# A change to a kernel

A Trainium2 kernel in Tile. Each change is traced through the code before it is run; then its result is given, and at the end why.

## The inputs

From the reference program:

~~~python
D_MODEL = 2048
BATCH = 1
SEQ = 256
DEPTH = 2
N_A_LAYERS = DEPTH // 2
N_B_LAYERS = DEPTH - N_A_LAYERS
SSM_GROUP = 16
SSM_GROUPS = D_MODEL // SSM_GROUP
SSM_STATE = 64
SCAN_CHUNK = 128
HEAD_DIM = 128
N_HEADS = D_MODEL // HEAD_DIM
DILATION_CFG = ((128, 1), (512, 4), (2048, 16))
N_GROUPS = len(DILATION_CFG)
ATTN_BLOCK = 128
D_FF = -(-8 * D_MODEL // (3 * 256)) * 256
EPS = 1e-6
kernel_name = 'yoco_s5_dilated_window_hybrid'
_drawn_inputs = setup_inputs
def setup_inputs(seed: int = 0) -> dict:
    key = jax.random.key(seed)
    ks = jax.random.split(key, 24)
    f32 = jnp.float32
    d = D_MODEL
    qkv_w = N_HEADS * HEAD_DIM
    nrm = lambda k, shape, scale: jax.random.normal(k, shape, f32) * scale
    n_idx = jnp.arange(SSM_STATE, dtype=f32)
    x = jax.random.normal(ks[0], (BATCH, SEQ, d), f32)
    mix_norm = 1.0 + nrm(ks[1], (DEPTH, d), 0.02)
    ffn_norm = 1.0 + nrm(ks[2], (DEPTH, d), 0.02)
    ssm_a_re = -0.5 + nrm(ks[3], (N_A_LAYERS, SSM_GROUPS, SSM_STATE), 0.01)
    ssm_a_im = math.pi * n_idx + nrm(ks[4], (N_A_LAYERS, SSM_GROUPS, SSM_STATE), 0.01)
    ssm_log_dt = jax.random.uniform(ks[5], (N_A_LAYERS, SSM_GROUPS), f32, math.log(1e-3), math.log(1e-1))
    ssm_b_re = nrm(ks[6], (N_A_LAYERS, SSM_GROUPS, SSM_STATE, SSM_GROUP), SSM_GROUP ** -0.5)
    ssm_b_im = nrm(ks[7], (N_A_LAYERS, SSM_GROUPS, SSM_STATE, SSM_GROUP), SSM_GROUP ** -0.5)
    ssm_c_re = nrm(ks[8], (N_A_LAYERS, SSM_GROUPS, SSM_GROUP, SSM_STATE), SSM_STATE ** -0.5)
    ssm_c_im = nrm(ks[9], (N_A_LAYERS, SSM_GROUPS, SSM_GROUP, SSM_STATE), SSM_STATE ** -0.5)
    ssm_d = nrm(ks[10], (N_A_LAYERS, d), 1.0)
    w_glu = nrm(ks[11], (N_A_LAYERS, d, 2 * d), d ** -0.5)
    kv_norm = 1.0 + nrm(ks[12], (d,), 0.02)
    w_kv = nrm(ks[13], (d, 2 * qkv_w), d ** -0.5)
    k_norm = 1.0 + nrm(ks[14], (HEAD_DIM,), 0.02)
    w_q = nrm(ks[15], (N_B_LAYERS, d, N_GROUPS * qkv_w), d ** -0.5)
    q_norm = 1.0 + nrm(ks[16], (N_B_LAYERS, N_GROUPS, HEAD_DIM), 0.02)
    w_o = nrm(ks[17], (N_B_LAYERS, qkv_w, d), qkv_w ** -0.5)
    w_gate_up = nrm(ks[18], (DEPTH, d, 2 * D_FF), d ** -0.5)
    w_down = nrm(ks[19], (DEPTH, D_FF, d), D_FF ** -0.5)
    return {'x': x, 'mix_norm': mix_norm, 'ffn_norm': ffn_norm,
            'ssm_a_re': ssm_a_re, 'ssm_a_im': ssm_a_im, 'ssm_log_dt': ssm_log_dt,
            'ssm_b_re': ssm_b_re, 'ssm_b_im': ssm_b_im, 'ssm_c_re': ssm_c_re, 'ssm_c_im': ssm_c_im,
            'ssm_d': ssm_d, 'w_glu': w_glu, 'kv_norm': kv_norm, 'w_kv': w_kv, 'k_norm': k_norm,
            'w_q': w_q, 'q_norm': q_norm, 'w_o': w_o, 'w_gate_up': w_gate_up, 'w_down': w_down}
def setup_inputs(seed=0):
    import zlib
    import numpy as np
    out = dict(_drawn_inputs(seed))
    spreads = {}
    factors = {'mix_norm': 5.224,
     'ffn_norm': 2.847,
     'ssm_a_re': 8.0,
     'kv_norm': 6.842,
     'k_norm': 8.0,
     'q_norm': 8.0}
    for name, (base, spread) in spreads.items():
        noise = np.random.default_rng([zlib.crc32(name.encode()), seed]).standard_normal(out[name].shape)
        drawn = base * np.exp(spread * noise) if base else spread * noise
        out[name] = jnp.asarray(drawn.astype(out[name].dtype))
    for name, factor in factors.items():
        out[name] = (out[name] * factor).astype(out[name].dtype)
    return out
~~~

## The kernel

This version passes the check below. Parts that the changes do not touch are left out, as marked.

~~~python
import itertools
import math
from contextlib import ExitStack
import numpy as np
import concourse.bacc as bacc
import concourse.bass as bass
import concourse.tile as tile
from concourse import bass_utils, mybir
from concourse._compat import with_exitstack
FP32 = mybir.dt.float32
F32R = mybir.dt.float32r
I32 = mybir.dt.int32
AF = mybir.ActivationFunctionType
ALU = mybir.AluOpType
AX = mybir.AxisListType
PSUM = bass.MemoryType.PSUM
P = 128
D = 2048
SEQ = 256
KT = 16
DFF = 5632
NF = DFF // 512
NH = 16
HD = 128
NG = 3
NR = 4
CL = 32
GI = 16
NS = 64
EPS = 1e-6
SM_SCALE = float(HD) ** -0.5
BIG = 1e30
MAGIC = 12582912.0
# ... lines 34 to 39 left out
SIN_C = [-1.66666666e-01, 8.33333133e-03, -1.98408945e-04, 2.75266386e-06, -2.39095852e-08]
COS_C = [-4.99999995e-01, 4.16666407e-02, -1.38884035e-03, 2.47618853e-05, -2.60770891e-07]
EXP_C = [1.0 / math.factorial(k) for k in range(8)]
NW = 8
WARM = 3
LEAD = 4
HALF1 = (0, 5, 1, 6, 2, 7, 4)
BSTEPS = (2, 2, 3)
class InOrder:
    def __init__(self, tc, engine):
        self.tc, self.engine = tc, engine
    def __getattr__(self, name):
        call = getattr(self.engine, name)
        return lambda *a, **k: self.tc.keep_in_program_order(call(*a, **k))
class Net:
    def __init__(self, ctx, tc, io):
        self.ctx, self.tc, self.nc, self.io = ctx, tc, tc.nc, io
        nc = self.nc
        self.const = ctx.enter_context(tc.tile_pool(name="const", bufs=1))
        self.xres = ctx.enter_context(tc.tile_pool(name="xres", bufs=2))
        self.act = ctx.enter_context(tc.tile_pool(name="act", bufs=6))
        self.ps_mm = ctx.enter_context(tc.tile_pool(name="ps_mm", bufs=4, space=PSUM))
        self.ps_tr = ctx.enter_context(tc.tile_pool(name="ps_tr", bufs=2, space=PSUM))
        self.ps_ms = ctx.enter_context(tc.tile_pool(name="ps_ms", bufs=2, space=PSUM))
        self.ident = self.const.tile([P, P], FP32, name="ident")
        self.mhalf = self.const.tile([P, 8], FP32, name="mhalf")
        nc.gpsimd.memset(self.mhalf, -0.5)
        self.now, self.todo = 0, {}
    def alloc_x(self):
        t = [self.xres.tile([P, 4, 512], FP32, name="xr", tag="xr") for _ in range(2)]
        self.x = [[t[th][:, nb] for nb in range(4)] for th in range(2)]
    def act_tile(self):
        return self.act.tile([P, 8, 2, SEQ], F32R, name="actt", tag="actt")
    def act_raw(self, shape):
        return self.act.tile(shape, FP32, name="actr", tag="actt")
    def open_weights(self):
        tc = self.tc
        self.wraw = self.ctx.enter_context(tc.tile_pool(name="wraw", bufs=3, side="right", reuse_waits="tile"))
        self.wsp = self.ctx.enter_context(tc.tile_pool(name="wsp", bufs=3, side="right", reuse_waits="tile"))
    def load_chunk(self, src, queue=None):
        raw = self.wraw.tile([P, 4, 512], FP32, name="raw")
        (queue or self.nc.sync).dma_start(out=raw, in_=src)
        return raw
    def split(self, raw, half, scalar=None, vector=None):
        r = raw[:, 2 * half:2 * half + 2]
        hi = self.wsp.tile([P, 2, 512], F32R, name="whi")
        lo = self.wsp.tile([P, 2, 512], F32R, name="wlo")
        (scalar or self.nc.scalar).copy(out=hi, in_=r)
        (vector or self.nc.vector).tensor_tensor(out=lo, in0=r, in1=hi.bitcast(FP32), op=ALU.subtract)
        return [(hi[:, k], lo[:, k]) for k in range(2)]
    def warm(self, n, src, tensor):
        ps = self.ps_tr.tile([P, P], FP32, name="tr")
        for _ in range(n):
            tensor.matmul(ps, lhsT=src, rhs=src, start=True, stop=True)
    def open_block(self, n, k0=0, ps=None):
        return [ps or [self.ps_mm.tile([P, 512], FP32, name="mm") for _ in range(2)], k0, n, k0]
    def products(self, blk, ws, lhs, tensor=None):
        ps, k, n, k0 = blk
        matmul = (tensor or self.nc.tensor).matmul
        for hi, lo in ws:
            a = lhs[k]
            for th in range(2):
                ts = slice(th * P, (th + 1) * P)
                matmul(ps[th], lhsT=a[:, 0, ts], rhs=hi, start=(k == k0), stop=False)
                matmul(ps[th], lhsT=a[:, 0, ts], rhs=lo, start=False, stop=False)
                matmul(ps[th], lhsT=a[:, 1, ts], rhs=hi, start=False, stop=(k == n - 1))
            k += 1
        blk[1] = k
    def feed(self, blk, src, lhs):
        raw = self.load_chunk(src)
        for ws in [self.split(raw, half) for half in range(2)]:
            self.products(blk, ws, lhs)
            for f in self.todo.pop(self.now, ()):
                f()
            self.now += 1
    def defer(self, n, f):
        self.todo.setdefault(self.now + n, []).append(f)
    def flush(self):
        for t in sorted(self.todo):
            for f in self.todo.pop(t):
                f()
    def block(self, srcs, lhs):
        blk = self.open_block(4 * len(srcs))
        for src in srcs:
            self.feed(blk, src, lhs)
        return blk[0]
    def residual(self, nb, ps, dst=None):
        nc = self.nc
        for th in range(2):
            nc.vector.tensor_tensor(out=(self.x[th][nb] if dst is None else dst[th]),
                                    in0=self.x[th][nb], in1=ps[th], op=ALU.add)
    def stats_begin(self):
        self.ss = [self.const.tile([P, 4], FP32, name=f"ss{th}", tag=f"ss{th}", bufs=2) for th in range(2)]
    def stats(self, work, nb):
        nc = self.nc
        for th in range(2):
            junk = work.tile([P, 512], FP32, name="junk")
            nc.scalar.activation(out=junk, in_=self.x[th][nb], func=AF.Square,
                                 accum_out=self.ss[th][:, nb:nb + 1])
    def stats_end(self):
        nc = self.nc
        rs = []
        for th in range(2):
            m = self.const.tile([P, 1], FP32, name=f"m{th}", tag=f"m{th}", bufs=2)
            r = self.const.tile([P, 1], FP32, name=f"r{th}", tag=f"r{th}", bufs=2)
            nc.vector.tensor_reduce(out=m, in_=self.ss[th], axis=AX.X, op=ALU.add)
            nc.vector.tensor_scalar(out=m, in0=m, scalar1=1.0 / D, scalar2=EPS, op0=ALU.mult, op1=ALU.add)
            nc.gpsimd.tensor_tensor(out=r, in0=m, in1=self.mhalf[:, 0:1], op=ALU.pow)
            rs.append(r)
        return rs
    def xT_part(self, nb, sets):
        nc = self.nc
        for kp in range(2):
            ps = self.ps_tr.tile([P, 2, SEQ], FP32, name="tr")
# ... lines 154 to 165 left out
    def new_lhs(self):
        t = [self.act_tile() for _ in range(2)]
        return [t[k // 8][:, k % 8] for k in range(KT)]
    def gain_tile(self, name):
        t = self.const.tile([P, KT], FP32, name=name)
        self.nc.sync.dma_start(out=t, in_=self.io[name])
        return t
    def s5_glu(self):
        tc, nc, io = self.tc, self.nc, self.io
        carry = tc.alloc_tile_pool(name="s5carry", bufs=1)
        late = tc.alloc_tile_pool(name="s5late", bufs=1)
        early = tc.alloc_tile_pool(name="s5early", bufs=1, side="right")
        V = nc.vector
        T, A, G, W, S = (InOrder(tc, e) for e in (nc.tensor, nc.scalar, nc.gpsimd, nc.vector, nc.sync))
        xc = self.act_raw([P, 32, 2, 4, GI])
        spp = early.tile([P, 3, 64], FP32, name="spp")
        nc.sync.dma_start(out=spp, in_=io["sp"])
        for q in range(2):
            nc.sync.dma_start(out=xc[:, 16 * q:16 * q + 16], in_=io["x_c"][:, 16 * q:16 * q + 16])
        ds = late.tile([P, 2, 64], FP32, name="ds")
        dmask = late.tile([P, GI], FP32, name="dmask")
        A.dma_start(out=ds, in_=io["dsk"])
        A.dma_start(out=dmask, in_=io["dmask"])
        junk = early.tile([P, 1], FP32, name="junk1")
        A.activation(out=junk, in_=self.mhalf[:, 0:1], func=AF.Square)
        pairs = early.tile([P, P], FP32, name="pairs")
        nc.sync.dma_start(out=pairs, in_=io["pairs"])
        bt = early.tile([P, 2, 64, GI], FP32, name="bt")
        gb = early.tile([P, 64, GI], FP32, name="gb")
        nc.sync.dma_start(out=gb, in_=io["gain_b"])
        for q in range(2):
            nc.sync.dma_start(out=bt[:, :, 32 * q:32 * q + 32], in_=io["b"][:, :, 32 * q:32 * q + 32])
        masks = late.tile([P, 2], FP32, name="masks")
        nc.sync.dma_start(out=masks, in_=io["masks"])
        nc.sync.dma_start(out=self.ident, in_=io["ident"])
        ct = self.xres.tile([P, 2, 64, GI], FP32, name="ct", tag="xr")
        nc.sync.dma_start(out=ct, in_=io["c"])
        zero = late.tile([P, 4 * 16 * GI], FP32, name="fpr")
        def tl(nm, n=64, dt=FP32, tag=None):
            return early.tile([P, n], dt, name=nm, **({"tag": tag} if tag else {}))
        def ts(out, i, s1, s2, o0, o1=None):
            if o1 is None:
                V.tensor_scalar(out=out, in0=i, scalar1=s1, scalar2=None, op0=o0)
            else:
                V.tensor_scalar(out=out, in0=i, scalar1=s1, scalar2=s2, op0=o0, op1=o1)
        def stt(out, i, s, j, o0, o1):
            V.scalar_tensor_tensor(out=out, in0=i, scalar=s, in1=j, op0=o0, op1=o1)
        def tt(out, i, j, o, eng=None):
            (eng or V).tensor_tensor(out=out, in0=i, in1=j, op=o)
        def run(*its):
            its = list(its)
            while its:
                for it in list(its):
                    op = next(it, None)
                    if op is None:
                        its.remove(it)
                    else:
                        op()
        def exp(out, x, nm):
            t, n, e = tl(nm + "t", tag="et"), tl(nm + "n", tag="en"), tl(nm + "e", 64, I32, "ee")
            ts(x, x, -87.0, 88.0, ALU.max, ALU.min)
            ts(t, x, LOG2E, MAGIC, ALU.mult, ALU.add)
            ts(n, t, -MAGIC, None, ALU.add)
            stt(x, n, -LN2_HI, x, ALU.mult, ALU.add)
            stt(x, n, -LN2_LO, x, ALU.mult, ALU.add)
            ts(e, n, float(2 ** 23), float(127 * 2 ** 23), ALU.mult, ALU.add)
            ts(t, x, EXP_C[7], None, ALU.mult)
            for k in range(6, 0, -1):
                stt(t, t, EXP_C[k], x, ALU.add, ALU.mult)
            stt(out, t, 1.0, e.bitcast(FP32), ALU.add, ALU.mult)
# ... lines 236 to 245 left out
        dsm = late.tile([P, GI, 64], FP32, name="dsm")
        def d_skip():
            for o in range(GI):
                yield lambda: A.activation(out=dsm[:, o], in_=ds[:, 0], func=AF.Copy, scale=dmask[:, o:o + 1])
        tt(ds[:, 0], ds[:, 0], ds[:, 1], ALU.mult, G)
        skips = d_skip()
        run(itertools.islice(skips, 13))
        ssc = early.tile([P, 2, 4], FP32, name="ssc")
        for q in range(2):
            for s in range(4):
                junk = early.tile([P, 32, GI], FP32, name="xjunk", tag="gt", bufs=3)
                A.activation(out=junk, in_=xc[:, 16 * q:16 * q + 16, :, s].rearrange("p j x i -> p (j x) i"),
                             func=AF.Square, accum_out=ssc[:, q, s:s + 1])
        ps = self.ps_ms.tile([P, 4], FP32, name="ms")
        for q in range(2):
            T.matmul(ps, lhsT=pairs, rhs=ssc[:, q], start=(q == 0), stop=(q == 1))
        rc = early.tile([P, 4], FP32, name="rc")
        self.warm(NW, pairs, T)
        A.activation(out=rc, in_=ps, func=AF.Copy, scale=1.0 / D, bias=EPS)
        G.tensor_tensor(out=rc, in0=rc, in1=self.mhalf[:, 0:4], op=ALU.pow)
        run(skips)
        lr, dt, mag = tl("lr"), tl("dt"), tl("mag")
        li = spp[:, 1]
        ldt = tl("ldt")
        V.tensor_copy(out=ldt, in_=spp[:, 2])
        exp(dt, ldt, "e1")
        ang, q, sn, cs = tl("ang"), tl("q"), tl("sn"), tl("cs")
        tt(ang, li, dt, ALU.mult)
        ts(q, ang, 1.0 / (2.0 * math.pi), MAGIC, ALU.mult, ALU.add)
        ts(q, q, -MAGIC, None, ALU.add)
        stt(ang, q, -TWO_PI_1, ang, ALU.mult, ALU.add)
        stt(ang, q, -TWO_PI_2, ang, ALU.mult, ALU.add)
        stt(ang, q, -TWO_PI_3, ang, ALU.mult, ALU.add)
        ts(ang, ang, 0.5, None, ALU.mult)
        tt(q, ang, ang, ALU.mult)
        for dst, cc in ((sn, SIN_C), (cs, COS_C)):
            ts(dst, q, cc[4], None, ALU.mult)
            for k in range(3, -1, -1):
                stt(dst, dst, cc[k], q, ALU.add, ALU.mult)
        stt(sn, sn, 1.0, ang, ALU.add, ALU.mult)
        ts(cs, cs, 1.0, None, ALU.add)
        xr = tl("xr")
        ts(lr, spp[:, 0], -1e-4, None, ALU.min)
        tt(xr, lr, dt, ALU.mult)
        exp(mag, xr, "e2")
        pz = late.tile([P, 4, 3, 64], FP32, name="pz")
        tab = self.ps_mm.tile([P, 2, 3, 64], FP32, name="mm")
        ga = [self.ps_mm.tile([P, 512], FP32, name="mm")]
        bp, bq = [self.ps_mm.tile([P, 512], FP32, name="mm") for _ in range(2)]
        ga.append(bq)
        ga = [t.rearrange("p (k m i) -> p k m i", k=2, i=GI) for t in ga]
        tab3 = bp[:, 256:448].rearrange("p (z m) -> p z m", z=3)
        tabs = [tab[:, 0], tab[:, 1], tab3]
        lam = pz[:, 0, 1:3]
        t1, t2 = tl("t1"), tl("t2")
        den, ca, cb_ = tl("den"), tl("ca"), tl("cb_")
        tt(den, lr, lr, ALU.mult)
        tt(t2, li, li, ALU.mult)
        tt(den, den, t2, ALU.add)
        V.reciprocal(out=den, in_=den)
        tt(ca, lr, den, ALU.mult)
        tt(cb_, li, den, ALU.mult)
        t3, t4 = tl("t3"), tl("t4")
        stt(t1, sn, 2.0, cs, ALU.mult, ALU.mult)
        tt(lam[:, 1], t1, mag, ALU.mult)
        stt(t3, sn, -2.0, sn, ALU.mult, ALU.mult)
        stt(lam[:, 0], t3, 1.0, mag, ALU.add, ALU.mult)
        stt(pz[:, 0, 0], t1, -1.0, mag, ALU.mult, ALU.mult)
        A.copy(out=tabs[0], in_=pz[:, 0])
        gpb = [early.tile([P, 2, 16, GI], FP32, name=f"gpb{k}") for k in range(2)]
        gqt = late.tile([P, 2, 2, 16, GI], FP32, name="gq", tag="gm", bufs=2)
        cut = lambda t, a: t[:, a:a + 128].rearrange("p (q k r m) -> p q k r m", q=2, k=2, r=2)
        fp, prq, fq, prp = cut(bp, 0), cut(bq, 0), cut(bq, 128), cut(bp, 128)
        fsc = [fp[:, 0], fq[:, 0], fp[:, 1], fq[:, 1]]
        prs = [prq[:, 0], prp[:, 0], prq[:, 1], prp[:, 1]]
        def power(t):
            pr = [bq[:, 0:128].rearrange("p (k m) -> p k m", k=2), early.tile([P, 2, 64], FP32, name="pr")]
            out, last = tabs[t] if t < 3 else pz[:, 3], pz[:, 0] if t == 1 else tabs[t - 1]
            for r in range(2):
                tt(pr[r], pz[:, 0, 1 - r:3 - r], last[:, 1 + r].unsqueeze(1).broadcast_to([P, 2, 64]), ALU.mult, W)
            tt(out[:, 1:3], pr[0], pr[1], ALU.add, W)
            W.scalar_tensor_tensor(out=out[:, 0], in0=pr[0][:, 1], scalar=-1.0, in1=pr[1][:, 1],
                                   op0=ALU.mult, op1=ALU.subtract)
        def table(out, par):
            src = pz[:, 3].rearrange("p z (q e m) -> p z q e m", q=2, e=2)
            for r in range(2):
                W.tensor_copy(out=out[:, :, :, r].rearrange("p q k m -> p k q m"), in_=src[:, 1 - r:3 - r, :, par])
        cf = late.tile([P, 3, 64], FP32, name="cform")
        def coefs():
            ni = lam[:, 1]
            stt(t1, lam[:, 0], -1.0, ca, ALU.add, ALU.mult)
            tt(t2, ni, cb_, ALU.mult)
            stt(t3, lam[:, 0], -1.0, cb_, ALU.add, ALU.mult)
            tt(t4, ni, ca, ALU.mult)
            tt(cf[:, 0], t1, t2, ALU.add)
            tt(cf[:, 1], t3, t4, ALU.subtract)
            ts(cf[:, 2], cf[:, 0], -1.0, None, ALU.mult)
        gps = [early.tile([P, 2, 16, 4, GI], FP32, name=f"gp{qr}") for qr in range(4)]
        def gain(qr, eng):
            mo = 16 * qr
            tt(gps[qr][:, :, :, 3], bt[:, :, mo:mo + 16],
               gb[:, mo:mo + 16].unsqueeze(1).broadcast_to([P, 2, 16, GI]), ALU.mult, eng)
        def scale_x(j0, n):
            for s in range(4):
                v = xc[:, j0:j0 + n, :, s].rearrange("p j x i -> p (j x) i")
                yield lambda: A.activation(out=v, in_=v, func=AF.Copy, scale=rc[:, s:s + 1])
        def scale_g(j0, n):
            v = xc[:, j0:j0 + n].rearrange("p j x s i -> p (j x) s i")
            tt(v, v, rc.unsqueeze(1).unsqueeze(3).broadcast_to([P, 2 * n, 4, GI]), ALU.mult, G)
        def u_T(h, g, pss, ys=(0, 1)):
            for j in range(8):
                for y in ys:
                    src = xc[64 * y:64 * y + 64, 16 * h + 8 * g + j].rearrange("p x s i -> p (x s i)")
                    T.transpose(out=pss[y][:, j], in_=src,
                                identity=self.ident[64 * y:64 * y + 64, 64 * y:64 * y + 64])
        def u_out(h, g, pss, ys=(0, 1)):
            for y in ys:
                for xx in range(2):
                    yield lambda: A.activation(out=ub[h][:, 8 * g:8 * g + 8, y, xx], in_=pss[y], func=AF.Copy,
                                               scale=masks[:, xx:xx + 1])
        def taps(qr, two=True):
            mo = 16 * qr
            g = gps[qr]
            def mul(s, r):
                pr = (ga, gpb)[r][s % 2 if two else 0]
                tt(pr, tabs[2 - s][:, 1 - r:3 - r, mo:mo + 16].unsqueeze(3).broadcast_to([P, 2, 16, GI]),
                   g[:, r, :, 3].unsqueeze(1).broadcast_to([P, 2, 16, GI]), ALU.mult, W)
            def add(s):
                b = s % 2 if two else 0
                tt(g[:, :, :, s], ga[b], gpb[b], ALU.add, W)
            seq = "m20 m21 m10 a2 m11 m00 a1 m01 a0" if two else "m20 m21 a2 m10 m11 a1 m00 m01 a0"
            for w in seq.split():
                if w[0] == "m":
                    yield lambda: mul(int(w[1]), int(w[2]))
                else:
                    yield lambda: add(int(w[1]))
        def taps_g(qr):
            mo = 16 * qr
            g = gps[qr]
            for s in range(2, -1, -1):
                for r in range(2):
                    tt(gqt[:, r], pz[:, 2 - s, 1 - r:3 - r, mo:mo + 16].unsqueeze(3).broadcast_to([P, 2, 16, GI]),
                       g[:, r, :, 3].unsqueeze(1).broadcast_to([P, 2, 16, GI]), ALU.mult, G)
                tt(g[:, :, :, s], gqt[:, 0], gqt[:, 1], ALU.add, G)
        def taps_T(i, warm=0):
            g, j2 = gps[i // 4], i % 4
            gtt = early.tile([P, 2, 2, P], FP32, name="gt", tag="gt", bufs=3)
            ps = self.ps_tr.tile([P, 2, 2, P], FP32, name="tr")
            for _ in range(warm):
                T.matmul(ps[:, 0, 0], lhsT=pairs, rhs=pairs, start=True, stop=True)
            for j in range(2):
                for ri in range(2):
                    T.transpose(out=ps[:, j, ri],
                                in_=g[:, ri, 4 * j2 + 2 * j:4 * j2 + 2 * j + 2].rearrange("p x s i -> p (x s i)"),
                                identity=self.ident)
            A.copy(out=gtt, in_=ps)
            return gtt
        def inject(i, gtt):
            qr, j2 = divmod(i, 4)
            st = sts[qr // 2][:, qr % 2]
            ps = self.ps_ms.tile([P, 2, 4, NS], FP32, name="ms")
            for j in range(2):
                ju = (qr % 2) * 8 + 2 * j2 + j
                for ri in range(2):
                    for y in range(2):
                        T.matmul(ps[64 * y:64 * y + 64, ri, 2 * j:2 * j + 2],
                                 lhsT=gtt[:, j, ri, 64 * y:64 * y + 64],
                                 rhs=ub[qr // 2][:, ju, y].rearrange("p x c -> p (x c)"),
                                 start=True, stop=True)
            A.copy(out=st[:, 1:64, :, 4 * j2:4 * j2 + 4], in_=ps[:, :, :, 0:63].rearrange("p r m c -> p c r m"))
        cp = carry.tile([P, 2, 64, GI], FP32, name="cp")
        def pair(out, f, src):
            pr = late.tile([P, 2, 2, 16, GI], FP32, name="fpr")
            for k in range(2):
                tt(pr[:, k], f[k].unsqueeze(3).broadcast_to([P, 2, 16, GI]), src, ALU.mult, G)
            tt(out, pr[:, :, 0], pr[:, :, 1], ALU.add, G)
        def build_c(qr):
            mo = 16 * qr
            pair(cp[:, :, mo:mo + 16], [cf[:, k:k + 2, mo:mo + 16] for k in range(2)], ct[:, :, mo:mo + 16])
        cbs = {}
        def m_operand(qr):
            for j4 in range(2):
                m0 = 16 * qr + 8 * j4
                cbs[qr, j4] = cb = early.tile([P, 2, 8, 2, GI], FP32, name="cb", tag="cb", bufs=2)
                for y in range(2):
                    yield lambda: A.activation(out=cb[:, :, :, y], in_=cp[:, :, m0:m0 + 8], func=AF.Copy,
                                               scale=masks[:, y:y + 1])
        def build_m(qr):
            ps = self.ps_ms.tile([P, GI, 16], FP32, name="ms")
            def col(j):
                for ri in range(2):
                    for xx in range(2):
                        T.matmul(ps[64 * xx:64 * xx + 64, :, 2 * j:2 * j + 2].rearrange("p o y -> p y o"),
                                 lhsT=gps[qr][:, ri, 2 * j + xx].rearrange("p s i -> p (s i)"),
                                 rhs=cbs[qr, j // 4][:, ri, 2 * (j % 4) + xx],
                                 start=(j == 0 and ri == 0), stop=False, skip_group_check=True)
            def out():
                T.matmul(ps, lhsT=self.ident, rhs=dsm[:, :, 16 * qr:16 * qr + 16], start=False, stop=True,
                         skip_group_check=True)
                A.copy(out=mt[:, 3, qr], in_=ps.rearrange("p o m -> p m o"))
                if qr % 2:
                    for t in range(3):
                        n = 16 * (t + 1)
                        for xx in range(2):
                            (S, A if qr == 3 else S)[xx].dma_start(
                                out=mt[64 * xx:64 * xx + n, t, qr - 1:qr + 1],
                                in_=mt[64 * xx + 64 - n:64 * xx + 64, 3, qr - 1:qr + 1])
# ... lines 453 to 475 left out
        def steps(n, *its):
            run(*[itertools.islice(it, 2 * n) for it in its])
        fds = {}
        def powers(qr):
            mo = 16 * qr
            for t in range(4):
                pair(fds[qr][:, t], [pz[:, t, 1 - k:3 - k, mo:mo + 16] for k in range(2)], cp[:, :, mo:mo + 16])
        def y_tiles(pool, nm):
            return [pool.tile([P, 8, 4, GI], FP32, name=nm) for _ in range(2)]
        def y_local(qr):
            pss = yl[qr]
            def col(jq):
                for y in range(2):
                    for xx in range(2):
                        T.matmul(pss[y][64 * xx:64 * xx + 64, jq],
                                 lhsT=ub[qr // 2][:, (qr % 2) * 8 + jq, y, xx],
                                 rhs=mt[:, :, qr, 2 * jq + y],
                                 start=(jq == 0), stop=False, skip_group_check=True)
            for jq in range(8):
                yield lambda: col(jq)
        def y_state(qr, c0, c1):
            st, pss = states[qr // 2], yl[qr]
            def col(jq):
                for ri in range(2):
                    for xx in range(2):
                        for y in range(2):
                            r = slice(64 * y, 64 * y + 64)
                            T.matmul(pss[y][64 * xx + c0:64 * xx + c1, jq],
                                     lhsT=st[r, qr % 2, c0:c1, ri, 2 * jq + xx],
                                     rhs=fds[qr][r, :, ri, 2 * jq + xx],
                                     start=(qr > 1 and jq == 0 and ri == 0), stop=(ri == 1), skip_group_check=True)
            for jq in range(8):
                yield lambda: col(jq)
        def gelu(pss, local=None):
            if local is not None:
                for y in range(2):
                    tt(local[:, y], pss[y], local[:, y], ALU.add, W)
                pss = [local[:, y] for y in range(2)]
            gm = late.tile([P, 2, 4, 4, 2, GI], FP32, name="gm", tag="gm", bufs=2)
            for j4 in range(2):
                for y in range(2):
                    A.activation(out=gm[:, j4, :, :, y].rearrange("p t j o -> p j t o"),
                                 in_=pss[y][:, 4 * j4:4 * j4 + 4], func=AF.Gelu_apprx_tanh)
            return gm
        for t in range(1, 4):
            power(t)
        gain(0, G)
        scale_g(16, 8)
        for qr in (1, 2, 3):
            gain(qr, G)
        run(scale_x(0, 16))
        A.copy(out=pz[:, 1], in_=tabs[1])
        A.copy(out=pz[:, 2], in_=tabs[2])
        for g in range(2):
            pss = y_tiles(*((self.ps_tr, "tr") if g == 0 else (self.ps_ms, "ms")))
            pss = [t.rearrange("p j t o -> p j (t o)") for t in pss]
            u_T(0, g, pss)
            run(u_out(0, g, pss))
        run(taps(0))
        run(taps(1))
        coefs()
        taps_g(3)
        build_c(0)
        for qr in (1, 2, 3):
            build_c(qr)
        sq = [scan(qr) for qr in range(4)]
        gtt = taps_T(0, WARM)
        xs = scale_x(24, 8)
        for i in range(4):
            g0, gtt = gtt, taps_T(i + 1)
            inject(i, g0)
            if i in (1, 2):
                ps = self.ps_ms.tile([P, 8, 4 * GI], FP32, name="ms")
                u_T(1, 0, {i - 1: ps}, (i - 1,))
                run(u_out(1, 0, {i - 1: ps}, (i - 1,)))
            if i == 3:
                run(itertools.islice(xs, 1))
# ... lines 553 to 557 left out
        yl = {1: y_tiles(self.ps_mm, "mm")}
        pss = [t.rearrange("p j t o -> p j (t o)") for t in yl[1]]
        outs, cops = u_out(1, 1, pss), m_operand(0)
        for i in range(4, 12):
# ... lines 562 to 567 left out
            elif i > 7:
                run(itertools.islice(outs if i < 10 else cops, 2))
        fds = {0: self.xres.tile([P, 4, 2, 16, GI], FP32, name="fdx", tag="xr")}
        powers(0)
        fds[1] = self.xres.tile([P, 4, 2, 16, GI], FP32, name="fdx", tag="xr")
        powers(1)
        states = [self.act_raw([P, 2, NS, 2, 16])]
        def make_m(qr):
            it = build_m(qr)
            for j4 in range(2):
                run(itertools.islice(it, 4))
                if qr < 3:
                    nxt = nxt if j4 else m_operand(qr + 1)
                    run(itertools.islice(nxt, 2))
            run(it)
        make_m(0)
        for i in range(12, 16):
            g0 = gtt
            gtt = taps_T(i + 1) if i < 15 else None
            inject(i, g0)
            if i == 12:
                make_m(1)
            if i == 14:
                make_m(2)
                run(y_local(1))
                states.append(self.act_raw([P, 2, NS, 2, 16]))
        make_m(3)
        run(*[itertools.islice(it, 65) for it in sq[0:2]])
        early.release()
        self.open_weights()
        aheads = tc.alloc_tile_pool(name="s5ahead", bufs=1, side="right")
        slots = [(b, c, h) for b in HALF1 for c in range(2) for h in range(2)]
        raws, ws, lhs = {}, {}, []
        def load(k, queue):
            b, c, _ = slots[k]
            raws[b, c] = self.load_chunk(io["w_glu"][b, c], queue)
        def high(k):
            b, c, h = slots[k]
            if (b, c) not in raws:
                load(k, S)
            r = raws[b, c][:, 2 * h:2 * h + 2]
            hi = self.wsp.tile([P, 2, 512], F32R, name="whi")
            lo = self.wsp.tile([P, 2, 512], F32R, name="wlo")
            A.copy(out=hi, in_=r)
            ws[k] = (r, hi, lo)
        warm = late.tile([P, 1], FP32, name="warm")
        A.activation(out=warm, in_=masks[:, 0:1], func=AF.Gelu_apprx_tanh)
        load(0, S)
        yl[0] = y_tiles(self.ps_tr, "tr")
        run(y_local(0))
        run(y_state(0, 0, 32))
        ahead = {}
        for qr in (2, 3):
            yl[qr] = y_tiles(self.ps_ms, "ms")
            run(y_local(qr))
            ahead[qr] = aheads.tile([P, 2, 8, 4, GI], FP32, name=f"ahead{qr}")
            for y in range(2):
                A.copy(out=ahead[qr][:, y], in_=yl[qr][y])
        high(0)
        high(1)
        run(sq[0], itertools.islice(sq[1], 52))
        def rest(k):
            r, hi, lo = ws[k]
            tt(lo, r, hi.bitcast(FP32), ALU.subtract, W)
        gtile = {}
        by_class = lambda v: v.rearrange("p (b t c) -> p b t c", b=2, t=4)
        by_half = lambda pt, xx: pt[:, :, xx].rearrange("p t (b c) -> p b t c", b=2)
        def turn(qr, j4):
            if qr % 2 == 0 and j4 == 0:
                gtile[qr // 2] = self.act_tile()
                lhs.extend(gtile[qr // 2][:, k] for k in range(8))
            pt = self.ps_ms.tile([P, 4, 2, NS], FP32, name="ms")
            for t in range(4):
                T.transpose(out=pt[:, t], in_=gms[qr][:, j4, t].rearrange("p j y o -> p (j y o)"),
                            identity=self.ident)
            for xx in range(2):
                A.copy(out=by_class(lhs[4 * qr + 2 * j4 + xx][:, 0]), in_=by_half(pt, xx))
            return pt
        def low(qr, j4, pt):
            for xx in range(2):
                a = lhs[4 * qr + 2 * j4 + xx]
                tt(by_class(a[:, 1]), by_half(pt, xx), by_class(a[:, 0]).bitcast(FP32), ALU.subtract, W)
        banks = [[t.rearrange("p a b c -> p (a b c)") for t in yl[qr]] for qr in range(2)]
        last = len(HALF1) - 1
# ... lines 652 to 674 left out
        for qr in (2, 3):
# ... lines 676 to 713 left out
                yl[3] = y_tiles(self.ps_mm, "mm")
# ... lines 715 to 722 left out
        with tc.tile_pool(name="glu", bufs=2, reuse_waits="tile") as work:
# ... lines 724 to 739 left out
            for nb in range(4):
                ps = whole(4 + nb)
                sg = []
                for th in range(2):
                    s = work.tile([P, 512], FP32, name="sg", bufs=4)
# ... lines 745 to 757 left out
    def ffn(self, layer, lhs, rs, nxt=None, out=None):
        nc, io = self.nc, self.io
        with self.tc.tile_pool(name=f"ffn{layer}", bufs=2, reuse_waits="tile") as work:
            rr = None
            for phase, fbs in enumerate((range(0, 6), range(6, NF))):
                hts = {}
                for f in fbs:
                    sg, hh = [], []
                    ps = self.block([io["w_gu"][layer, f, c] for c in range(4)], lhs)
                    for th in range(2):
                        s = work.tile([P, 512], FP32, name="sg", bufs=4)
# ... lines 769 to 777 left out
                    for kp in range(2):
                        pt = self.ps_tr.tile([P, 2, SEQ], FP32, name="tr")
# ... lines 780 to 794 left out
                for nb in range(4):
                    ps = self.block([io["w_down"][layer, nb, f] for f in fbs], hts)
                    if last and out is not None:
                        for th in range(2):
                            o = work.tile([P, 512], FP32, name="o")
# ... lines 800 to 808 left out
    def attention(self, kvl, ql, rs, gain):
        nc, io, tc = self.nc, self.io, self.tc
        work = tc.alloc_tile_pool(name="attn", bufs=2, reuse_waits="tile")
        dms = [work.tile([P, 3 * P * (th + 1) // 2], FP32, name=f"dm{th}", bufs=1) for th in range(2)]
        hg = work.tile([P, 4], FP32, name="hg", bufs=1)
# ... lines 814 to 817 left out
        for th in range(2):
            t = work.tile([P, 1], FP32, name=f"r2{th}", bufs=1)
            nc.vector.tensor_scalar(out=t, in0=rs[th], scalar1=rs[th], scalar2=1.0 / HD, op0=ALU.mult, op1=ALU.mult)
            r2.append(t)
        def head_stats(ps):
            ssq = work.tile([P, 2, 4], FP32, name="ssq")
            sc = work.tile([P, 2, 4], FP32, name="sc")
            for th in range(2):
                sq = work.tile([P, 4, HD], FP32, name="sq", bufs=1)
                nc.scalar.activation(out=sq, in_=ps[th].rearrange("p (h e) -> p h e", h=4), func=AF.Square)
                nc.vector.tensor_reduce(out=ssq[:, th], in_=sq, axis=AX.X, op=ALU.add)
                nc.vector.tensor_scalar(out=ssq[:, th], in0=ssq[:, th], scalar1=r2[th], scalar2=EPS,
                                        op0=ALU.mult, op1=ALU.add)
            nc.gpsimd.tensor_tensor(out=sc, in0=ssq, in1=self.mhalf.rearrange("p (a b) -> p a b", a=2), op=ALU.pow)
            return sc
        def head_apply(ps, sc):
            ns = []
            for th in range(2):
                nc.vector.tensor_scalar(out=sc[:, th], in0=sc[:, th], scalar1=rs[th], scalar2=None, op0=ALU.mult)
                qs = work.tile([P, 4, HD], FP32, name="qs", bufs=2)
                nc.vector.tensor_tensor(out=qs, in0=ps[th].rearrange("p (h e) -> p h e", h=4),
                                        in1=sc[:, th].unsqueeze(2).broadcast_to([P, 4, HD]), op=ALU.mult)
                ns.append(qs)
            return ns
        def head_norm(ps):
            return head_apply(ps, head_stats(ps))
        def heads_T(ns, hp):
            pt = self.ps_tr.tile([P, 2, SEQ], FP32, name="tr")
            for hh in range(2):
                for th in range(2):
                    nc.tensor.transpose(out=pt[:, hh, th * P:(th + 1) * P], in_=ns[th][:, 2 * hp + hh],
                                        identity=self.ident)
            return pt
        kT = self.act_raw([P, NH, SEQ])
        vv = self.act_raw([P, 2, D])
        def k_T(ns, nb, hp):
            pt = heads_T(ns, hp)
            h = 4 * nb + 2 * hp
            nc.scalar.activation(out=kT[:, h:h + 2], in_=pt, func=AF.Copy, scale=hg[:, 3:4])
# ... lines 857 to 868 left out
        def q_T(ns, b, hp):
            pt = heads_T(ns, hp)
            if hp == 0:
                qT[b] = work.tile([P, 4, SEQ], FP32, name="qT", bufs=4)
            for k in range(2):
                u = 2 * hp + k
                g = (4 * b + u) % NG
                nc.scalar.activation(out=qT[b][:, u], in_=pt[:, k], func=AF.Copy, scale=hg[:, g:g + 1])
        def scores(h, th):
# ... lines 878 to 882 left out
            sc = work.tile([P, n + 2 * m], FP32, name=f"s{th}", bufs=1)
            dm = dms[th]
            pool, nm = ((self.ps_tr, "tr"), (self.ps_ms, "ms"))[th]
            ps = pool.tile([P, n + 2 * m], FP32, name=nm)
# ... lines 887 to 898 left out
            mx = work.tile([P, 1], FP32, name="mx")
            nc.vector.tensor_reduce(out=mx, in_=sc, axis=AX.X, op=ALU.max)
            nc.vector.tensor_scalar(out=mx, in0=mx, scalar1=-SM_SCALE, scalar2=None, op0=ALU.mult)
            z = work.tile([P, 1], FP32, name="z")
            nc.scalar.activation(out=sc, in_=sc, func=AF.Exp, scale=SM_SCALE, bias=mx, accum_out=z)
            nc.vector.reciprocal(out=z, in_=z)
            pr = work.tile([P, n], FP32, name=f"p{th}", bufs=2)
# ... lines 906 to 913 left out
        def p_T(h):
            pp = [pps.pop((h, th)) for th in range(2)]
            pt = self.ps_tr.tile([P, 3, P], FP32, name="tr")
            nc.tensor.transpose(out=pt[:, 0], in_=pp[0], identity=self.ident)
            nc.tensor.transpose(out=pt[:, 1], in_=pp[1][:, 0:P], identity=self.ident)
            nc.tensor.transpose(out=pt[:, 2], in_=pp[1][:, P:SEQ], identity=self.ident)
            pTs[h] = work.tile([P, 3, P], FP32, name="pT", bufs=1)
            nc.scalar.copy(out=pTs[h], in_=pt)
        def values(h):
            pT = pTs.pop(h)
            po = self.ps_ms.tile([P, SEQ], FP32, name="ms")
            nc.tensor.matmul(po, lhsT=vv[:, 0, h * HD:(h + 1) * HD], rhs=pT[:, 0:2].rearrange("p a b -> p (a b)"),
                             start=True, stop=False)
            nc.tensor.matmul(po[:, P:SEQ], lhsT=vv[:, 1, h * HD:(h + 1) * HD], rhs=pT[:, 2],
                             start=False, stop=True)
            a = oT[h]
            nc.scalar.copy(out=a[:, 0], in_=po)
            nc.vector.tensor_tensor(out=a[:, 1], in0=po, in1=a[:, 0].bitcast(FP32), op=ALU.subtract)
        NQ = NG * 4
# ... lines 933 to 955 left out
        for nb in range(4):
# ... lines 957 to 962 left out
            for th in range(2):
                junk = work.tile([P, 512], FP32, name="sq", tag="sq", bufs=1)
# ... lines 965 to 971 left out
def yoco_kernel(ctx: ExitStack, tc: tile.TileContext, io: dict):
    net = Net(ctx, tc, io)
    (l0,), rs, gains = net.s5_glu()
    (kvl, ql), rs = net.ffn(0, l0, rs, nxt=[gains["g_kv"], gains["g_mix1"]])
    l1, rs = net.attention(kvl, ql, rs, gains["g_ffn1"])
    net.ffn(1, l1, rs, out=io["out"])
def _chunks(w):
    k, n = w.shape
    return np.ascontiguousarray(w.reshape(k // 512, 4, P, n // 512, 512).transpose(3, 0, 2, 1, 4))
def _tokens():
    return np.arange(SEQ).reshape(2, CL, NR).transpose(0, 2, 1).reshape(SEQ)
def _layouts(x, mix_norm, ffn_norm, ssm_a_re, ssm_a_im, ssm_log_dt, ssm_b_re, ssm_b_im, ssm_c_re, ssm_c_im,
             ssm_d, w_glu, kv_norm, w_kv, k_norm, w_q, q_norm, w_o, w_gate_up, w_down):
    f = np.float32
    ca = np.ascontiguousarray
    def gmaj(a):
        r = a.reshape((32, 2, 2) + a.shape[1:])
        return r
    def pstate(a):
        return gmaj(a).transpose(1, 3, 0, 2).reshape(P, 64)
    ldt = np.broadcast_to(ssm_log_dt[0][:, None], (128, NS))
    sp = np.stack([pstate(ssm_a_re[0]), pstate(ssm_a_im[0]), pstate(ldt)], axis=1)
    def pb(a):
        return gmaj(a).transpose(1, 3, 0, 2, 4).reshape(P, 64, GI)
    b = np.stack([pb(ssm_b_re[0]), pb(ssm_b_im[0])], axis=1)
    cT = [ssm_c_re[0].transpose(0, 2, 1), ssm_c_im[0].transpose(0, 2, 1)]
    c = np.stack([pb(t) for t in cT], axis=1)
    pairs = np.tile(np.eye(NS, dtype=f), (2, 2))
    gm = mix_norm[0].reshape(32, 2, 2, GI)
    gain_b = np.broadcast_to(gm.transpose(1, 0, 2, 3)[:, None], (2, NS, 32, 2, GI)).reshape(P, 64, GI)
    def xrow(a):
        r = a.reshape(32, 2, 2, GI).transpose(2, 3, 0, 1).reshape(2, 1, GI, 64)
        return np.broadcast_to(r, (2, 4, GI, 64)).reshape(P, 64)
    dsk = np.stack([xrow(ssm_d[0]), xrow(mix_norm[0])], axis=1)
    dmask = np.zeros((2, 4, GI, GI), f)
    dmask[:, 3] = np.eye(GI, dtype=f)
    dmask = dmask.reshape(P, GI)
    rows = np.arange(P)
    masks = np.stack([rows < 64, rows >= 64], axis=1).astype(f)
    x2 = x.reshape(SEQ, D)
    wg = w_glu[0].reshape(8, 4, 2, 2, GI, 2 * D).transpose(0, 3, 1, 2, 4, 5).reshape(D, 2 * D)
    tok = _tokens()
    dd = tok[:, None] - tok[None, :]
    oks = [(dd >= 0) & (dd <= 128), (dd >= 0) & (dd % 4 == 0), (dd >= 0) & (dd % 16 == 0)]
    full = [np.where(o, dd, BIG).astype(f) for o in oks]
    dist = []
    for th in range(2):
        rows = [d[th * P:(th + 1) * P, 0:(th + 1) * P] for d in full]
        own = [np.concatenate([d[CL * r:CL * r + CL].reshape(CL, th + 1, NR, CL)[:, :, r] for r in range(NR)])
               for d in rows[1:]]
        dist.append(np.concatenate([rows[0]] + [d.reshape(P, -1) for d in own], axis=1))
    def gv(v):
        return ca(v.reshape(KT, P).T)
    return {
        "ident": np.eye(P, dtype=f),
        "sp": sp, "b": b, "c": c, "pairs": pairs, "gain_b": gain_b, "dsk": dsk, "dmask": dmask, "masks": masks,
        "x_c": x2.reshape(NS, 4, 2, 16, 2, 2, GI).transpose(4, 0, 2, 3, 5, 1, 6).reshape(P, 32, 2, 4, GI), "x_t": x2[tok].reshape(2, P, D),
        "g_ffn0": gv(ffn_norm[0]), "g_ffn1": gv(ffn_norm[1]), "g_mix1": gv(mix_norm[1]), "g_kv": gv(kv_norm),
        "headg": np.concatenate([q_norm[0], k_norm[None]], axis=0).T,
        "dist0": dist[0], "dist1": dist[1],
        "w_glu": _chunks(wg), "w_kv": _chunks(w_kv), "w_q": _chunks(w_q[0].reshape(D, NG, NH, HD).transpose(0, 2, 1, 3).reshape(D, NG * NH * HD)), "w_o": _chunks(w_o[0]),
        "w_gu": np.stack([_chunks(w_gate_up[i]) for i in range(2)]),
        "w_down": np.stack([_chunks(w_down[i]) for i in range(2)]),
    }
def kernel(**inputs):
    arrays = {k: np.ascontiguousarray(v) for k, v in _layouts(**{k: np.asarray(v) for k, v in inputs.items()}).items()}
    nc = bacc.Bacc("TRN2", target_bir_lowering=False, num_devices=1)
    io = {k: nc.dram_tensor(k, v.shape, FP32, kind="ExternalInput").ap() for k, v in arrays.items()}
    out = nc.dram_tensor("out", (2, P, D), FP32, kind="ExternalOutput")
    io["out"] = out.ap()
    with tile.TileContext(nc) as tc:
        yoco_kernel(tc, io)
    res = bass_utils.run_bass_kernel_spmd(nc, [arrays], core_ids=[0])
    out = np.empty((SEQ, D), np.float32)
    out[_tokens()] = res.results[0]["out"].reshape(SEQ, D)
    return out.reshape(1, SEQ, D)
~~~

## The check

Each version is built for the chip and then run in the instruction-level simulator with its race detector on. The run must end, and the outputs must be finite and agree with the reference within bounds. A version can fail by a data race, a semaphore race, a deadlock, NaN or inf, wrong values, a read of memory that it has not written, or a refusal by the build. The simulator fills memory that was never written with NaN and refuses most reads of bytes that still belong to an earlier tile. Tile gives a tile its slot at its first write; tiles of one tag take their slots in the order in which the code first writes them, while other ready work may be reordered; a deadlock over slots is found when the kernel is built.

## Change 1, to the kernel above

~~~diff
--- before.py
+++ after.py
@@ -178,14 +178,12 @@
         V = nc.vector
         T, A, G, W, S = (InOrder(tc, e) for e in (nc.tensor, nc.scalar, nc.gpsimd, nc.vector, nc.sync))
         xc = self.act_raw([P, 32, 2, 4, GI])
-        spp = early.tile([P, 3, 64], FP32, name="spp")
-        nc.sync.dma_start(out=spp, in_=io["sp"])
+        sp = late.tile([P, 5 * 64 + GI + 2], FP32, name="sp")
+        nc.sync.dma_start(out=sp, in_=io["sp"])
+        spp, ds = [sp[:, a:b].rearrange("p (k m) -> p k m", m=64) for a, b in ((0, 192), (192, 320))]
+        dmask, masks = sp[:, 320:320 + GI], sp[:, 320 + GI:]
         for q in range(2):
             nc.sync.dma_start(out=xc[:, 16 * q:16 * q + 16], in_=io["x_c"][:, 16 * q:16 * q + 16])
-        ds = late.tile([P, 2, 64], FP32, name="ds")
-        dmask = late.tile([P, GI], FP32, name="dmask")
-        A.dma_start(out=ds, in_=io["dsk"])
-        A.dma_start(out=dmask, in_=io["dmask"])
         junk = early.tile([P, 1], FP32, name="junk1")
         A.activation(out=junk, in_=self.mhalf[:, 0:1], func=AF.Square)
         pairs = early.tile([P, P], FP32, name="pairs")
@@ -195,8 +193,6 @@
         nc.sync.dma_start(out=gb, in_=io["gain_b"])
         for q in range(2):
             nc.sync.dma_start(out=bt[:, :, 32 * q:32 * q + 32], in_=io["b"][:, :, 32 * q:32 * q + 32])
-        masks = late.tile([P, 2], FP32, name="masks")
-        nc.sync.dma_start(out=masks, in_=io["masks"])
         nc.sync.dma_start(out=self.ident, in_=io["ident"])
         ct = self.xres.tile([P, 2, 64, GI], FP32, name="ct", tag="xr")
         nc.sync.dma_start(out=ct, in_=io["c"])
@@ -263,7 +259,6 @@
         self.warm(NW, pairs, T)
         A.activation(out=rc, in_=ps, func=AF.Copy, scale=1.0 / D, bias=EPS)
         G.tensor_tensor(out=rc, in0=rc, in1=self.mhalf[:, 0:4], op=ALU.pow)
-        run(skips)
         lr, dt, mag = tl("lr"), tl("dt"), tl("mag")
         li = spp[:, 1]
         ldt = tl("ldt")
@@ -289,7 +284,8 @@
         tt(xr, lr, dt, ALU.mult)
         exp(mag, xr, "e2")
         pz = late.tile([P, 4, 3, 64], FP32, name="pz")
-        tab = self.ps_mm.tile([P, 2, 3, 64], FP32, name="mm")
+        tb = self.ps_mm.tile([P, 512], FP32, name="mm")
+        tab = tb[:, 0:384].rearrange("p (t z m) -> p t z m", t=2, z=3)
         ga = [self.ps_mm.tile([P, 512], FP32, name="mm")]
         bp, bq = [self.ps_mm.tile([P, 512], FP32, name="mm") for _ in range(2)]
         ga.append(bq)
@@ -312,6 +308,7 @@
         stt(lam[:, 0], t3, 1.0, mag, ALU.add, ALU.mult)
         stt(pz[:, 0, 0], t1, -1.0, mag, ALU.mult, ALU.mult)
         A.copy(out=tabs[0], in_=pz[:, 0])
+        run(skips)
         gpb = [early.tile([P, 2, 16, GI], FP32, name=f"gpb{k}") for k in range(2)]
         gqt = late.tile([P, 2, 2, 16, GI], FP32, name="gq", tag="gm", bufs=2)
         cut = lambda t, a: t[:, a:a + 128].rearrange("p (q k r m) -> p q k r m", q=2, k=2, r=2)
@@ -319,13 +316,16 @@
         fsc = [fp[:, 0], fq[:, 0], fp[:, 1], fq[:, 1]]
         prs = [prq[:, 0], prp[:, 0], prq[:, 1], prp[:, 1]]
         def power(t):
-            pr = [bq[:, 0:128].rearrange("p (k m) -> p k m", k=2), early.tile([P, 2, 64], FP32, name="pr")]
+            run(power_ops(t))
+        def power_ops(t):
+            pr = [tb[:, 384:512].rearrange("p (k m) -> p k m", k=2), early.tile([P, 2, 64], FP32, name="pr")]
             out, last = tabs[t] if t < 3 else pz[:, 3], pz[:, 0] if t == 1 else tabs[t - 1]
             for r in range(2):
-                tt(pr[r], pz[:, 0, 1 - r:3 - r], last[:, 1 + r].unsqueeze(1).broadcast_to([P, 2, 64]), ALU.mult, W)
-            tt(out[:, 1:3], pr[0], pr[1], ALU.add, W)
-            W.scalar_tensor_tensor(out=out[:, 0], in0=pr[0][:, 1], scalar=-1.0, in1=pr[1][:, 1],
-                                   op0=ALU.mult, op1=ALU.subtract)
+                yield lambda: tt(pr[r], pz[:, 0, 1 - r:3 - r], last[:, 1 + r].unsqueeze(1).broadcast_to([P, 2, 64]),
+                                 ALU.mult, W)
+            yield lambda: tt(out[:, 1:3], pr[0], pr[1], ALU.add, W)
+            yield lambda: W.scalar_tensor_tensor(out=out[:, 0], in0=pr[0][:, 1], scalar=-1.0, in1=pr[1][:, 1],
+                                                 op0=ALU.mult, op1=ALU.subtract)
         def table(out, par):
             src = pz[:, 3].rearrange("p z (q e m) -> p z q e m", q=2, e=2)
             for r in range(2):
@@ -333,13 +333,16 @@
         cf = late.tile([P, 3, 64], FP32, name="cform")
         def coefs():
             ni = lam[:, 1]
-            stt(t1, lam[:, 0], -1.0, ca, ALU.add, ALU.mult)
-            tt(t2, ni, cb_, ALU.mult)
-            stt(t3, lam[:, 0], -1.0, cb_, ALU.add, ALU.mult)
-            tt(t4, ni, ca, ALU.mult)
-            tt(cf[:, 0], t1, t2, ALU.add)
-            tt(cf[:, 1], t3, t4, ALU.subtract)
-            ts(cf[:, 2], cf[:, 0], -1.0, None, ALU.mult)
+            wstt = lambda out, j: W.scalar_tensor_tensor(out=out, in0=lam[:, 0], scalar=-1.0, in1=j,
+                                                         op0=ALU.add, op1=ALU.mult)
+            yield lambda: wstt(t1, ca)
+            yield lambda: tt(t2, ni, cb_, ALU.mult, W)
+            yield lambda: wstt(t3, cb_)
+            yield lambda: tt(t4, ni, ca, ALU.mult, W)
+            yield lambda: tt(cf[:, 0], t1, t2, ALU.add, W)
+            yield lambda: tt(cf[:, 1], t3, t4, ALU.subtract, W)
+            yield lambda: W.scalar_tensor_tensor(out=cf[:, 2], in0=t1, scalar=-1.0, in1=t2,
+                                                 op0=ALU.mult, op1=ALU.subtract)
         gps = [early.tile([P, 2, 16, 4, GI], FP32, name=f"gp{qr}") for qr in range(4)]
         def gain(qr, eng):
             mo = 16 * qr
@@ -517,23 +520,24 @@
                     A.activation(out=gm[:, j4, :, :, y].rearrange("p t j o -> p j t o"),
                                  in_=pss[y][:, 4 * j4:4 * j4 + 4], func=AF.Gelu_apprx_tanh)
             return gm
-        for t in range(1, 4):
+        for t in range(1, 3):
             power(t)
         gain(0, G)
         scale_g(16, 8)
         for qr in (1, 2, 3):
             gain(qr, G)
-        run(scale_x(0, 16))
+        xs = scale_x(0, 16)
+        run(itertools.islice(xs, 2))
         A.copy(out=pz[:, 1], in_=tabs[1])
         A.copy(out=pz[:, 2], in_=tabs[2])
+        run(xs)
         for g in range(2):
             pss = y_tiles(*((self.ps_tr, "tr") if g == 0 else (self.ps_ms, "ms")))
             pss = [t.rearrange("p j t o -> p j (t o)") for t in pss]
             u_T(0, g, pss)
             run(u_out(0, g, pss))
-        run(taps(0))
-        run(taps(1))
-        coefs()
+        run(taps(0), power_ops(3))
+        run(taps(1), coefs())
         taps_g(3)
         build_c(0)
         for qr in (1, 2, 3):
@@ -581,17 +585,17 @@
                     run(itertools.islice(nxt, 2))
             run(it)
         make_m(0)
+        make_m(1)
         for i in range(12, 16):
             g0 = gtt
             gtt = taps_T(i + 1) if i < 15 else None
             inject(i, g0)
-            if i == 12:
-                make_m(1)
-            if i == 14:
+            if i == 13:
                 make_m(2)
                 run(y_local(1))
                 states.append(self.act_raw([P, 2, NS, 2, 16]))
-        make_m(3)
+            if i == 14:
+                make_m(3)
         run(*[itertools.islice(it, 65) for it in sq[0:2]])
         early.release()
         self.open_weights()
@@ -615,7 +619,6 @@
         load(0, S)
         yl[0] = y_tiles(self.ps_tr, "tr")
         run(y_local(0))
-        run(y_state(0, 0, 32))
         ahead = {}
         for qr in (2, 3):
             yl[qr] = y_tiles(self.ps_ms, "ms")
@@ -623,6 +626,8 @@
             ahead[qr] = aheads.tile([P, 2, 8, 4, GI], FP32, name=f"ahead{qr}")
             for y in range(2):
                 A.copy(out=ahead[qr][:, y], in_=yl[qr][y])
+            if qr == 2:
+                run(y_state(0, 0, 32))
         high(0)
         high(1)
         run(sq[0], itertools.islice(sq[1], 52))
@@ -1008,6 +1013,7 @@
     dmask = dmask.reshape(P, GI)
     rows = np.arange(P)
     masks = np.stack([rows < 64, rows >= 64], axis=1).astype(f)
+    sp = np.concatenate([sp.reshape(P, -1), dsk.reshape(P, -1), dmask, masks], axis=1)
     x2 = x.reshape(SEQ, D)
     wg = w_glu[0].reshape(8, 4, 2, 2, GI, 2 * D).transpose(0, 3, 1, 2, 4, 5).reshape(D, 2 * D)
     tok = _tokens()
@@ -1024,7 +1030,7 @@
         return ca(v.reshape(KT, P).T)
     return {
         "ident": np.eye(P, dtype=f),
-        "sp": sp, "b": b, "c": c, "pairs": pairs, "gain_b": gain_b, "dsk": dsk, "dmask": dmask, "masks": masks,
+        "sp": sp, "b": b, "c": c, "pairs": pairs, "gain_b": gain_b,
         "x_c": x2.reshape(NS, 4, 2, 16, 2, 2, GI).transpose(4, 0, 2, 3, 5, 1, 6).reshape(P, 32, 2, 4, GI), "x_t": x2[tok].reshape(2, P, D),
         "g_ffn0": gv(ffn_norm[0]), "g_ffn1": gv(ffn_norm[1]), "g_mix1": gv(mix_norm[1]), "g_kv": gv(kv_norm),
         "headg": np.concatenate([q_norm[0], k_norm[None]], axis=0).T,
~~~

### Trace

1. The diff, hunk by hunk.
- (a) One late tile `sp` [P, 338] and one DMA replace `spp`, `ds`, `dmask`, `masks` and four DMAs.
- (b) `run(skips)` moves behind `A.copy(out=tabs[0], ...)`.
- (c) `tab` becomes columns 0:384 of a full-bank tile `tb`, tag "mm".
- (d) `power` becomes the generator `power_ops`; its PSUM product moves from `bq[:, 0:128]` to `tb[:, 384:512]`.
- (e) `coefs` becomes a generator on `W`, with `cf[:, 2]` taken from `t1`, `t2`.
- (f) `power(3)` interleaves with `taps(0)` and `coefs` with `taps(1)`; `scale_x(0, 16)` is cut in two around the `pz` copies.
- (g) `make_m(1)` precedes the loop; `make_m(2)` and `y_local(1)` go to i == 13, `make_m(3)` to i == 14.
- (h) `y_state(0, 0, 32)` runs after qr 2's `ahead` copies.
- (i) The host concatenates `sp`; three inputs go.

2. Do the packed columns line up? The host joins [P, 3·64], [P, 2·64], [P, 16], [P, 2]: 192 + 128 + 16 + 2 = 338, and the tile is 5·64 + 16 + 2 = 338. The views are 0:192 as [P, 3, 64], 192:320 as [P, 2, 64], 320:336 and 336:338. All pieces are float32. At the concatenation `sp` is the [P, 3, 64] stack and `dmask` is already reshaped to (P, GI). No printed line reads `io["dsk"]`, `io["dmask"]` or `io["masks"]` afterwards. One DMA fills every byte before any reader.

3. Does the in-place `tt(ds[:, 0], ds[:, 0], ds[:, 1], ALU.mult, G)` disturb other fields? It writes columns 192:256 only. `li` is 64:128 and `masks` is 336:338. The `d_skip` activations read `ds[:, 0]` after it in program order, so Tile gives them the dependency.

4. Space. Before: 768 + 512 + 64 + 8 = 1352 bytes; now 338·4 = 1352. While `early` lives, the sum is unchanged apart from padding. After `early.release()` the left side holds 768 bytes more. The right side then holds `wraw` 24 KiB, `wsp` 24 KiB and `aheads` 8 KiB, 56 KiB together. `early` held four `gps` of 8 KiB, `bt` 8, `gb` 4, `gpb` 4, `gt` 6, `cb` 4, 58 KiB before its small tiles, so that phase is not the tighter one. The GLU total cannot be formed, since its release lines are left out; the growth is small.

5. Does moving `run(skips)` lose work or stall? `islice` took 13 of 16; the last three now follow `A.copy(out=tabs[0])`, which waits only on Vector results. `dsm` is first read by the final matmul of `build_m`, far later. Each lambda is called by `run` before its generator resumes, so `o` is 13, 14, 15.

6. The four "mm" tiles. First writes were `tab`, `bq`, `bp`, `ga[0]`; now `tb` (ACT copy), `bp` (power 2 writing `tab3`), `ga[0]` (m20), `bq` (m10). Four slots are free for four tiles, so none waits. Could the changed order harm `yl[1]`, the next "mm" user? The language allocates from a free pool; `bp` and `bq` stay for the scan through `fsc` and `prs`, while `tb` and `ga[0]` become free after the taps. The set that is freed is the same. `tb`'s added use, power 3, is over before `taps(1)`, which reads `tabs` anyway.

7. Are the PSUM operands legal? The Trainium skill's PSUM page allows VectorE one PSUM tensor input and reads a second as zeros. Trip t=1: `last` is `pz[:, 0]`, SBUF; the products go to `tb` and to the early tile `pr`; the add reads one PSUM and one SBUF operand. Trip t=2: `last = tabs[1]`, PSUM, against `pz`, SBUF. Trip t=3: `last = tabs[2]`, PSUM, with `out = pz[:, 3]`, SBUF. The negative imaginary line likewise reads `pr[0]` in PSUM and `pr[1]` in SBUF. Everything is fp32 and starts at partition 0.

8. Does power 3 clash with `taps(0)`? The interleave is m20, product r=0, m21, product r=1, m10, add, a2, negation, then the rest. The taps write `ga[0]`, `bq`, `gpb` and `gps[0]`; power 3 writes `tb[:, 384:512]`, `pr` and `pz[:, 3]`. With the old home `bq[:, 0:128]`, m10 would have overwritten the product before the add; the new home, `pr = [tb[:, 384:512]...`, closes that. The tables at `tb[:, 0:384]` are disjoint from 384:512. Within the generator `pr`, `out` and `last` are that call's own, and `r` is read at once.

9. ACT reads `tb` and `bp` through `A.copy(out=pz[:, 1], ...)` and the next copy while W may touch those banks. Is a collision possible? Both are accesses to one tile, and the language states that Tile serializes same-bank pairs of two engines within a tensor. No cycle: the copies wait on power 2, while power 3 follows the copies. `pz[:, 3]` is first read later, by `table` and `powers`; `taps_g` reads `pz[:, 0:3]` only.

10. `scale_x`: two of four ops, the copies, then `run(xs)` for the rest, all before `u_T(0, ...)`. The name `xs` is rebound later, after exhaustion.

11. `coefs`: `cf[:, 2]` = −t1 − t2 = −(t1 + t2), the old value up to rounding. `t1`, `t2` are not rewritten in between. Seven ops against nine taps ops, both exhausted before `build_c(0)`; all operands are SBUF.

12. `make_m` order. `make_m(0)` consumes `cbs[0, *]` and emits `cbs[1, 0]` after columns 0–3 and `cbs[1, 1]` after 4–7 (the yields of `build_m` are partly left out). Call 1 emits 2's operands and call 2 emits 3's; the sequence 0, 1, 2, 3 holds. `gps[1]`, `gps[2]` and `gps[3]` have already been transposed in earlier trips, the last by `taps_T(15)` at i = 14 before `make_m(3)`. `cp` is complete from `build_c`.

13. "ms" slots: make 0, make 1, inject 12, inject 13, make 2, inject 14, make 3, inject 15. Each is evacuated by an ACT copy that follows its own matmuls, and both engines keep program order, so two slots suffice. `make_m(3)`'s A-queue DMA waits on the preceding A copy, which precedes it; it delays ACT but closes no cycle.

14. `y_local(1)` at i = 13 reads `mt[:, :, 1]`, whose shifted rows come from `make_m(1)`'s DMAs, emitted before the loop; the dependency is tracked. It overwrites `yl[1]` after `u_out(1, 1)` ran at i = 8 and 9. `states.append` only names a tile; its slot comes at the first write, in the scan, after the loop.

15. `y_state(0, 0, 32)` accumulates into `yl[0]` in "tr" banks after `y_local(0)`. Between them `y_local(2)` starts groups in "ms" banks, so its clears cannot reach `yl[0]`'s bits. It still precedes `run(sq[0], ...)`, so it reads the same scan states. T waits there on W; those scan steps are emitted before it and need only earlier work, and `y_local(3)` then waits on the ACT copies of `yl[2]`, which need only `y_local(2)` and earlier work.

16. No fault stands. The riskiest new access is power 3's PSUM product inside `taps(0)`, closed by its private columns `tb[:, 384:512]`. What remains open is unprinted: the scan, and the GLU space. The forecast is a pass.

Verdict before the run: it passes the check (chance of passing: 88 in 100).

### Result

The version passed the check.

## Why change 1 passed

A near version produced NaN or inf:

~~~text
NonfiniteError: actr_107 has 1 nonfinite elements, 0.008138020833333332%
~~~

From that version to this one:

~~~diff
--- before.py
+++ after.py
@@ -285,5 +285,6 @@
         exp(mag, xr, "e2")
         pz = late.tile([P, 4, 3, 64], FP32, name="pz")
-        tab = self.ps_mm.tile([P, 2, 3, 64], FP32, name="mm")
+        tb = self.ps_mm.tile([P, 512], FP32, name="mm")
+        tab = tb[:, 0:384].rearrange("p (t z m) -> p t z m", t=2, z=3)
         ga = [self.ps_mm.tile([P, 512], FP32, name="mm")]
         bp, bq = [self.ps_mm.tile([P, 512], FP32, name="mm") for _ in range(2)]
@@ -318,5 +319,5 @@
             run(power_ops(t))
         def power_ops(t):
-            pr = [bq[:, 0:128].rearrange("p (k m) -> p k m", k=2), early.tile([P, 2, 64], FP32, name="pr")]
+            pr = [tb[:, 384:512].rearrange("p (k m) -> p k m", k=2), early.tile([P, 2, 64], FP32, name="pr")]
             out, last = tabs[t] if t < 3 else pz[:, 3], pz[:, 0] if t == 1 else tabs[t - 1]
             for r in range(2):
~~~

The risky place is `run(taps(0), power_ops(3))`. `run` takes one operation from each generator in turn: m20, product r=0, m21, product r=1, m10, add, a2, negation.

The passing version puts the first product in `tb[:, 384:512]`. No tap writes there: the taps' products go to `ga` and `gpb`, and the tables fill `tb[:, 0:384]` and `bp[:, 256:448]`.

In the near version that product sat in `bq[:, 0:128]`. `ga[1]` is `bq` viewed as k=2, m=16, i=16, so m10 writes all 512 columns, and it does so before the add and the negation read the product. All these operations go through `W`, in program order. Nothing races, and the bytes read are written and belong to that tile, but the numbers are tap products. So `pz[:, 3]`, the fourth power, is wrong.

The message reports one nonfinite element in an `actr` tile; its percentage is 1 in 12288. Likely this is a state tile, where the scan's recurrence overflowed on a wrong power; the scan is left out. The two versions differ only in the product's home and the bank that holds it.

The deciding rule comes from the code: a scratch area must not be rewritten between its write and its last read. In the starting kernel `power(3)` finished before `taps(0)`, which kept `bq` safe.

On a chip. No chip run of this version is shown, and a pass in the simulator leaves that open.

The trace in hindsight. Step 8 decided it: it ran the interleave, placed m10 between the first product and the add, and named the old home as the fault, closed by `tb[:, 384:512]`. The near run agrees with that.

Steps 12 to 15 lean partly on left-out lines: `build_m`'s yields, and the scan's writes. Step 14's "first write, in the scan, after the loop" is a guess, since the lines that set up the scan and `sts` are not printed. The pass settles the open doubts on the GLU space and on the slot order in steps 4, 6 and 13.

To carry over. When two generators are interleaved on one engine, write out the merged order and check that no operation of one rewrites scratch that the other has written and still has to read, aliases such as `ga[1]` and `bq` included.
